# Column sums of the later modulation jobs: 32×32 Vector transposes and one reduction, finished by four small selector matmuls

A Trainium2 kernel in raw Bass, reviewed for correctness before it was run.

## The reference

~~~python
import jax, jax.numpy as jnp
from jax import lax
import numpy as np
D_MODEL = 1024
BATCH = 1
SEQ = 128
DEPTH = 2
DEC_BATCH = 1
DEC_SEQ = 512
PAST_LEN = 128
GRID_W = 64
D_SSM = 1024
HEAD_DIM_SSM = 64
N_HEADS_SSM = D_SSM // HEAD_DIM_SSM
N_GROUPS_SSM = 4
D_STATE = 128
D_CONV = 5
SSD_CHUNK = 128
CONV_DIM = D_SSM + 2 * N_GROUPS_SSM * D_STATE
D_GMLP = 1024
N_GROUPS_GMLP = 8
GMLP_GROUP_DIM = D_GMLP // N_GROUPS_GMLP
GMLP_CHUNK = 128
IN_SIZES = (CONV_DIM, D_SSM, 2 * N_HEADS_SSM, D_GMLP, D_GMLP, D_GMLP, D_MODEL, D_MODEL)
D_IN = CONV_DIM + D_SSM + 2 * N_HEADS_SSM + 3 * D_GMLP + 2 * D_MODEL
EPS = 1e-6
kernel_name = 'hybrid_ssd_gmlp_diffusion_step'
def _split_points(sizes):
    pts, acc = [], 0
    for s in sizes[:-1]:
        acc += s
        pts.append(acc)
    return pts
def rms_norm(x, w):
    xf = x.astype(jnp.float32)
    y = xf * lax.rsqrt(jnp.mean(xf * xf, axis=-1, keepdims=True) + EPS)
    return (y * w.astype(jnp.float32)).astype(x.dtype)
def layer_norm(x, w, b):
    xf = x.astype(jnp.float32)
    mu = jnp.mean(xf, axis=-1, keepdims=True)
    xc = xf - mu
    y = xc * lax.rsqrt(jnp.mean(xc * xc, axis=-1, keepdims=True) + EPS)
    return (y * w.astype(jnp.float32) + b.astype(jnp.float32)).astype(x.dtype)
def _dwconv(x, w, b):
    y = lax.conv_general_dilated(x, w[:, None, :], window_strides=(1,), padding='SAME',
                                 dimension_numbers=('NWC', 'WIO', 'NWC'),
                                 feature_group_count=x.shape[-1])
    return y + b
def _grid_to_col_major(t, rows):
    b, l = t.shape[:2]
    rest = t.shape[2:]
    return t.reshape((b, rows, GRID_W) + rest).swapaxes(1, 2).reshape((b, l) + rest)
def _col_major_to_grid(t, rows):
    b, l = t.shape[:2]
    rest = t.shape[2:]
    return t.reshape((b, GRID_W, rows) + rest).swapaxes(1, 2).reshape((b, l) + rest)
def _segsum(a):
    cs = jnp.cumsum(a, axis=-1)
    diff = cs[..., :, None] - cs[..., None, :]
    t = a.shape[-1]
    mask = jnp.tril(jnp.ones((t, t), dtype=bool))
    return jnp.where(mask, diff, -jnp.inf)
def _ssd_scan(x, dt, a, b_mat, c_mat, h0):
    bsz, l, h, p = x.shape
    n = b_mat.shape[-1]
    rep = h // b_mat.shape[2]
    nc = l // SSD_CHUNK
    bh = jnp.repeat(b_mat, rep, axis=2).reshape(bsz, nc, SSD_CHUNK, h, n)
    chh = jnp.repeat(c_mat, rep, axis=2).reshape(bsz, nc, SSD_CHUNK, h, n)
    xc = (x * dt[..., None]).reshape(bsz, nc, SSD_CHUNK, h, p)
    a_dt = (dt * a).reshape(bsz, nc, SSD_CHUNK, h).transpose(0, 3, 1, 2)
    a_cum = jnp.cumsum(a_dt, axis=-1)
    lmat = jnp.exp(_segsum(a_dt))
    y_diag = jnp.einsum('bclhn,bcshn,bhcls,bcshp->bclhp', chh, bh, lmat, xc)
    decay_states = jnp.exp(a_cum[..., -1:] - a_cum)
    states = jnp.einsum('bcshn,bhcs,bcshp->bchpn', bh, decay_states, xc)
    states = jnp.concatenate([h0[:, None], states], axis=1)
    chunk_decay = jnp.exp(_segsum(jnp.pad(a_cum[..., -1], ((0, 0), (0, 0), (1, 0)))))
    new_states = jnp.einsum('bhzc,bchpn->bzhpn', chunk_decay, states)
    states_in, final = new_states[:, :-1], new_states[:, -1]
    y_off = jnp.einsum('bclhn,bchpn,bhcl->bclhp', chh, states_in, jnp.exp(a_cum))
    return (y_diag + y_off).reshape(bsz, l, h, p), final
def _ssd_branch(xbc_raw, dt_raw, z, h0, conv_w, conv_b, dt_bias, a_log, d_skip, ssm_norm_w, rows):
    col_major = rows is not None
    if col_major:
        xbc_raw = _grid_to_col_major(xbc_raw, rows)
        dt_raw = _grid_to_col_major(dt_raw, rows)
    xbc = jax.nn.silu(_dwconv(xbc_raw, conv_w, conv_b))
    bsz, l, _ = xbc.shape
    xs, bm, cm = jnp.split(xbc, [D_SSM, D_SSM + N_GROUPS_SSM * D_STATE], axis=-1)
    f32 = jnp.float32
    xs = xs.reshape(bsz, l, N_HEADS_SSM, HEAD_DIM_SSM).astype(f32)
    bm = bm.reshape(bsz, l, N_GROUPS_SSM, D_STATE).astype(f32)
    cm = cm.reshape(bsz, l, N_GROUPS_SSM, D_STATE).astype(f32)
    dt = jax.nn.softplus(dt_raw.astype(f32).reshape(bsz, l, 2, N_HEADS_SSM) + dt_bias.astype(f32))
    a = -jnp.exp(a_log.astype(f32))
    h0 = h0.astype(f32)
    y_f, h_f = _ssd_scan(xs, dt[:, :, 0], a[0], bm, cm, h0[:, 0])
    y_b, h_b = _ssd_scan(jnp.flip(xs, 1), jnp.flip(dt[:, :, 1], 1), a[1],
                         jnp.flip(bm, 1), jnp.flip(cm, 1), h0[:, 1])
    y = y_f + jnp.flip(y_b, 1) + d_skip.astype(f32)[:, None] * xs
    y = y.reshape(bsz, l, D_SSM).astype(z.dtype)
    if col_major:
        y = _col_major_to_grid(y, rows)
    y = rms_norm(y * jax.nn.silu(z), ssm_norm_w)
    return y, jnp.stack([h_f, h_b], axis=1)
def _gmlp_branch(u_raw, v_raw, z, ln_w, ln_b, w_sp, b_sp):
    u = jax.nn.gelu(u_raw)
    v = layer_norm(jax.nn.gelu(v_raw), ln_w, ln_b)
    bsz, l, _ = v.shape
    vg = v.reshape(bsz, l // GMLP_CHUNK, GMLP_CHUNK, N_GROUPS_GMLP, GMLP_GROUP_DIM)
    s = jnp.einsum('gts,bnsgc->bntgc', w_sp, vg) + b_sp.T[None, None, :, :, None]
    return u * s.reshape(bsz, l, D_GMLP) * jax.nn.silu(z)
def _layer(x, mod, h0, lw, rows):
    (w_in, norm_w, conv_w, conv_b, dt_bias, a_log, d_skip, ssm_norm_w, w_out_m,
     sgu_ln_w, sgu_ln_b, w_sp, b_sp, w_out_g, w_out) = lw
    shift, scale, gate = jnp.split(mod, 3, axis=-1)
    h = rms_norm(x, norm_w) * (1 + scale[:, None]) + shift[:, None]
    proj = h @ w_in
    xbc_raw, z_m, dt_raw, u_raw, v_raw, z_g, gl_m, gl_g = jnp.split(
        proj, _split_points(IN_SIZES), axis=-1)
    y_m, h_fin = _ssd_branch(xbc_raw, dt_raw, z_m, h0, conv_w, conv_b, dt_bias, a_log,
                             d_skip, ssm_norm_w, rows)
    y_g = _gmlp_branch(u_raw, v_raw, z_g, sgu_ln_w, sgu_ln_b, w_sp, b_sp)
    merged = jax.nn.sigmoid(gl_m) * (y_m @ w_out_m) + jax.nn.sigmoid(gl_g) * (y_g @ w_out_g)
    return x + gate[:, None] * (merged @ w_out), h_fin
def setup_inputs(seed: int = 0) -> dict:
    key = jax.random.key(seed)
    ks = jax.random.split(key, 24)
    nrm = jax.random.normal
    f32 = jnp.float32
    dt_lo = CONV_DIM + D_SSM
    dt_hi = dt_lo + 2 * N_HEADS_SSM
    w_in = nrm(ks[5], (DEPTH, D_MODEL, D_IN), f32) * D_MODEL ** -0.5
    w_in = w_in.at[:, :, dt_lo:dt_hi].multiply(0.1)
    dt_init = jnp.exp(jax.random.uniform(ks[8], (DEPTH, 2, N_HEADS_SSM), f32,
                                         np.log(1e-3), np.log(1e-1)))
    dt_bias = dt_init + jnp.log(-jnp.expm1(-dt_init))
    return {
        'x_prompt': nrm(ks[0], (BATCH, SEQ, D_MODEL), f32),
        'x_sample': nrm(ks[1], (DEC_BATCH, DEC_SEQ, D_MODEL), f32),
        'state_ssm': 0.5 * nrm(ks[2], (DEC_BATCH, DEPTH, 2, N_HEADS_SSM, HEAD_DIM_SSM, D_STATE), f32),
        'c': nrm(ks[3], (DEC_BATCH, D_MODEL), f32),
        'c_ctx': nrm(ks[4], (D_MODEL,), f32),
        'w_ada': nrm(ks[6], (DEPTH, D_MODEL, 3 * D_MODEL), f32) * 0.5 * D_MODEL ** -0.5,
        'b_ada': 0.01 * nrm(ks[7], (DEPTH, 3 * D_MODEL), f32),
        'norm_w': 1.0 + 0.1 * nrm(ks[9], (DEPTH, D_MODEL), f32),
        'w_in': w_in,
        'conv_w': nrm(ks[10], (DEPTH, D_CONV, CONV_DIM), f32) * D_CONV ** -0.5,
        'conv_b': 0.01 * nrm(ks[11], (DEPTH, CONV_DIM), f32),
        'dt_bias': dt_bias,
        'a_log': jnp.log(jax.random.uniform(ks[12], (DEPTH, 2, N_HEADS_SSM), f32, 1.0, 16.0)),
        'd_skip': 1.0 + 0.1 * nrm(ks[13], (DEPTH, N_HEADS_SSM), f32),
        'ssm_norm_w': 1.0 + 0.1 * nrm(ks[14], (DEPTH, D_SSM), f32),
        'w_out_m': nrm(ks[15], (DEPTH, D_SSM, D_MODEL), f32) * D_SSM ** -0.5,
        'sgu_ln_w': 1.0 + 0.1 * nrm(ks[16], (DEPTH, D_GMLP), f32),
        'sgu_ln_b': 0.1 * nrm(ks[17], (DEPTH, D_GMLP), f32),
        'w_sp': nrm(ks[18], (DEPTH, N_GROUPS_GMLP, GMLP_CHUNK, GMLP_CHUNK), f32) * GMLP_CHUNK ** -0.5,
        'b_sp': 1.0 + 0.1 * nrm(ks[19], (DEPTH, N_GROUPS_GMLP, GMLP_CHUNK), f32),
        'w_out_g': nrm(ks[20], (DEPTH, D_GMLP, D_MODEL), f32) * D_GMLP ** -0.5,
        'w_out': nrm(ks[21], (DEPTH, D_MODEL, D_MODEL), f32) * D_MODEL ** -0.5,
        'final_norm_w': 1.0 + 0.1 * nrm(ks[22], (D_MODEL,), f32),
    }
def reference(x_prompt, x_sample, state_ssm, c, c_ctx, w_ada, b_ada, norm_w, w_in, conv_w,
              conv_b, dt_bias, a_log, d_skip, ssm_norm_w, w_out_m, sgu_ln_w, sgu_ln_b,
              w_sp, b_sp, w_out_g, w_out, final_norm_w):
    rows = x_sample.shape[1] // GRID_W
    h_ctx = x_prompt
    h_lat = x_sample
    h0_ctx = jnp.zeros((x_prompt.shape[0], 2, N_HEADS_SSM, HEAD_DIM_SSM, D_STATE), jnp.float32)
    silu_c = jax.nn.silu(c)
    silu_cctx = jax.nn.silu(c_ctx)[None, :]
    ctx_states = []
    for i in range(DEPTH):
        lw = (w_in[i], norm_w[i], conv_w[i], conv_b[i], dt_bias[i], a_log[i], d_skip[i],
              ssm_norm_w[i], w_out_m[i], sgu_ln_w[i], sgu_ln_b[i], w_sp[i], b_sp[i],
              w_out_g[i], w_out[i])
        mod_ctx = silu_cctx @ w_ada[i] + b_ada[i]
        mod_lat = silu_c @ w_ada[i] + b_ada[i]
        h_ctx, st = _layer(h_ctx, mod_ctx, h0_ctx, lw, None)
        ctx_states.append(st.astype(x_prompt.dtype))
        h_lat, _ = _layer(h_lat, mod_lat, state_ssm[:, i], lw, rows if i % 2 == 1 else None)
    new_state_ssm = jnp.stack(ctx_states, axis=1)
    y_prompt = rms_norm(h_ctx, final_norm_w)
    y_sample = rms_norm(h_lat, final_norm_w)
    return (y_prompt, y_sample, new_state_ssm)
_drawn_inputs = setup_inputs
def setup_inputs(seed=0):
    import zlib
    import numpy as np
    out = dict(_drawn_inputs(seed))
    spreads = {}
    factors = {'conv_b': 2.886,
     'd_skip': 12.576,
     'sgu_ln_w': 5.518,
     'sgu_ln_b': 4.897,
     'b_sp': 5.325,
     'ssm_norm_w': 2.768}
    for name, (base, spread) in spreads.items():
        noise = np.random.default_rng([zlib.crc32(name.encode()), seed]).standard_normal(out[name].shape)
        drawn = base * np.exp(spread * noise) if base else spread * noise
        out[name] = __import__('jax').numpy.asarray(drawn.astype(out[name].dtype))
    for name, factor in factors.items():
        out[name] = (out[name] * factor).astype(out[name].dtype)
    return out
~~~

## The kernel before

This version passed the check below.

Parts that the change does not touch are left out, as marked.

~~~python
from contextlib import ExitStack
import concourse.bass as bass
from concourse import mybir
P = 128
DEPTH, DM = 2, 1024
KC = DM // P
CTX, LAT = 128, 512
TOK = CTX + LAT
HALF = TOK // 2
GW, GH = 64, LAT // 64
NCH = TOK // P
NH, HD, NG = 16, 64, 4
HPG = NH // NG
GC = HPG * HD
TAPS = 5
PAD = TAPS // 2
CW = CTX + PAD + LAT
LAT0 = CTX + PAD
RAW = CW + 2 * PAD
PITCH = (RAW + 7) // 8 * 8
NCONV = 16
EPS = 1e-6
NT = NCONV + 8 + 16 + 8 + 32 + 8
N_TILES = 1 + NT
LAST = ((0, 3), (3, 5))
LAST_KS = (((0, 3), (3, 5), (5, 8)), ((0, 2), (2, 4), (4, 6), (6, 8)))
V_AT = (3, 4, 9, 10, 15, 16, 22, 23)
CONV_AT = tuple(p for p in range(24) if p not in V_AT)
T_UZ, T_G, T_ZM, T_M, T_OUT = 24, 40, 56, 64, 80
GLM_AT = (T_M, T_M + 1) + tuple(T_M + 2 * j for j in range(2, 8))
OM_AT = (T_M + 2, T_M + 3) + tuple(T_M + 2 * j + 1 for j in range(2, 8))
RAWT = NRAW = 3
DTG = 4
WQ = 4
KS = [k + KC // 2 * half for k in range(KC // 2) for half in (0, 1)]
# ... lines 36 to 53 left out
ACC_USES = accumulator_uses()
# ... lines 55 to 68 left out
ALU = mybir.AluOpType
ACT = mybir.ActivationFunctionType
AXX = mybir.AxisListType.X
A_UNITS = [(c, g) for g in range(NG) for c in range(NCH)]
B_UNITS = [(c, g) for c in range(NCH) for g in range(NG)]
NU = len(A_UNITS)
A_AT = [(18 + a, 2) for a in range(7)] + [(25 + a // 3, 2 + 3 * (a % 3)) for a in range(14)]
X_AT = [(p + 2, 4) for p in CONV_AT[8:14]] + [(24, 3), (24, 6)]
V_BANK = (1, 1, 3, 1)
PBB_AT = (26, 8)
SP_AT = [(29, 4), (30, 4), (31, 4), (33, 4), (35, 4), (37, 4), (38, 6), (39, 6)]
B_AT = [divmod(8 * T_G + 6 * b, 8) for b in range(NU + 2)]
B_AT = [(T_G - 2, 4), (T_G - 1, 8)] + [(p, k + 1) for p, k in B_AT[2:]]
STANDS = sorted([(at, "a", n) for n, at in enumerate(A_AT)] + [(at, "x", n) for n, at in enumerate(X_AT)]
# ... lines 83 to 86 left out
JOBS_FIRST = [(0, q, h) for h in (0, 1) for q in (1, 0)]
NF = len(JOBS_FIRST)
JOBS_LATER = [(0, 2, 0), (0, 2, 1)] + [(1, q, h) for q in (1, 0, 2) for h in (0, 1)]
ADA_AT = [[T_ZM + 3, T_ZM + 5, T_ZM + 7] + [T_M + n for n in range(17)] + [T_OUT + n + 1 for n in range(4)],
          [T_M + n + 1 for n in range(8)]]
ADA_BASE = (0, 24)
JOB_AT = [{T_M + 2: 1, T_M + 6: 2, T_M + 10: 3, T_M + 14: 4, T_OUT + 1: 5, T_OUT + 5: 6}, {T_M + 6: 7, T_M + 10: 8}]
# ... lines 94 to 111 left out
class Chain:
# ... lines 113 to 118 left out
    def wait(self, n=None):
        self.eng.wait_ge(self.sem, self.n if n is None else n)
    def link(self, ins):
        self.mark(ins)
        self.wait()
def build(nc, xT, wts, wada, cT, bada, normw, finalw, ssmw, convw, dtb, alog, dskip, lnw, lnb,
          wsp, bsp, h0, yT, st_out, x_mid, cum_dram):
    ctx = ExitStack()
    mga_dram = nc.dram_tensor("mga_dram", (P, KC, TOK), F32, kind="Internal").ap()
    xf_dram = nc.dram_tensor("xf_dram", (P, KC, TOK), F32, kind="Internal").ap()
    ex_dram = nc.dram_tensor("ex_dram", (DEPTH, NG, 2, HPG, TOK), F32, kind="Internal").ap()
    pos = [1152]
    def region(nbytes):
        at = pos[0]
        pos[0] += (nbytes + 31) // 32 * 32
# ... lines 134 to 137 left out
    def new(name, shape, dt=F32):
        n = 4
        for s in shape[1:]:
            n *= s
        return place(name, shape, region(n), dt)
    ACTB = KC * TOK * 4
    h_hi = new("h_hi", [P, KC, TOK], F32R)
    r_hl = region(ACTB)
    h_lo = place("h_lo", [P, KC, TOK], r_hl, F32R)
    h_pre = place("h_pre", [P, KC, TOK], r_hl)
    w_st = new("w_st", [P, 2, KC * P])
    w_hi = new("w_hi", [P, 2, KC * P], F32R)
    w_lo = new("w_lo", [P, 2, KC * P], F32R)
    r_v = region(ACTB)
    v_tok = place("v_tok", [P, KC, NCH, P], r_v)
    yg_hi = place("yg_hi", [P, KC, TOK], r_v, F32R)
    mg = place("mg", [P, KC, TOK], r_v)
    xf = place("xf", [P, KC, TOK], r_v)
    mh_lo = place("mh_lo", [P, KC, TOK], r_v, F32R)
    r_uz = region(KC * (TOK + 2) * 4)
    p_lo = place("p_lo", [P, KC, TOK + 2], r_uz, F32R)
    uz = place("uz", [P, KC, TOK], r_uz)
    yg_lo = place("yg_lo", [P, KC, TOK], r_uz, F32R)
    mga = place("mga", [P, KC, TOK], r_uz)
    r_r = region(ACTB)
    mh_hi = place("mh_hi", [P, KC, TOK], r_r, F32R)
    r_x = region(ACTB)
    x_tok = place("x_tok", [P, NCH, DM], r_x)
    xr = place("xr", [P, KC, TOK], r_x)
    r_bc = region(8 * CW * 4)
    bc = place("bc", [P, 8, CW], r_bc)
    ym_lo = place("ym_lo", [P, KC, TOK], r_bc, F32R)
    p_hi = place("p_hi", [P, KC, TOK + 2], r_bc, F32R)
    r_t = region(ACTB)
    ym_hi = place("ym_hi", [P, KC, TOK], r_t, F32R)
    raw = place("raw", [P, 2, PITCH], r_t)
# ... lines 174 to 181 left out
    gm = place("gm", [P, 2, 2, P], r_t + 16384)
    yab = place("yab", [P, 2, GC], r_t + 18432)
    scan_tmp = place("scan_tmp", [P, DM], r_t + 4096)
    wsp_sb = place("wsp_sb", [P, 8, P], r_t + 8192)
    pbb = place("pbb", [P, 8, P], r_t + 12288)
    ctx_st = place("ctx_st", [P, 2 * GC], r_t + 18432)
    r_wp = region(8 * DM)
    ada_st = place("ada_st", [P, 2, 2, 512], r_wp)
    ada_pre = place("ada_pre", [P, 4 * NF - 1, 2, 512], r_v)
    r_c = region(5 * TOK * 4)
    c_buf = [place(f"c_buf{i}", [P, TOK], r_c + i * TOK * 4) for i in range(5)]
    dtw = place("dtw", [P, KC, 32], r_c + TOK * 4)
    xw = place("xw", [P, 2, 2, HPG, HD], r_c + 2 * TOK * 4)
    bt = place("bt", [P, 2, P], r_c + 2 * TOK * 4 + 4096)
    dtx = place("dtx", [P, 4, NCH, 32], r_uz)
    cum_bc = [place(f"cum_bc{i}", [P, 2, HPG, P], at) for i, at in enumerate((r_t + 4096, r_c + 2 * TOK * 4))]
    r_a0, r_a1 = region(4096), region(4096)
    ada_row = place("ada_row", [P, 2, 512], r_a1)
    ada_acc = [place(f"ada_acc{i}", [P, 2, 512], at) for i, at in enumerate((r_a0, r_a1))]
    st_at = [r_r + i * 4096 for i in range(5)] + [r_wp, r_wp + 4096, r_a0]
    states = [place(f"states{i}", [P, DM], at) for i, at in enumerate(st_at)]
    tm = place("tm", [P, NCH, 64], r_a1)
    ex = place("ex", [P, 4, NCH, NH], r_a1 + 1280)
    ncf = place("ncf", [P, NCH, NH], r_a1 + 2560)
    ebs = place("ebs", [P, NCH, NH], r_a1 + 2880)
    r_cum = region(TOK * 4)
    cum_t = place("cum_t", [80, TOK], r_cum)
    ex_bc = [place(f"ex_bc{i}", [P, 2, GC], at) for i, at in enumerate((r_cum, region(2 * GC * 4)))]
    ssq = place("ssq", [P, TOK], r_cum)
    tri = new("tri", [P, 2, P])
    maskb = new("maskb", [P, P])
    ident = new("ident", [P, P])
    ones = new("ones", [P, P])
    c_sb = new("c_sb", [P, KC, 2])
    sc = new("sc", [P, 2, KC, 2])
    mods = new("mods", [P, DEPTH * 3, 2, KC])
    amul = new("amul", [P, DEPTH, 2, KC])
    bada_sb = new("bada_sb", [P, DEPTH * 3, KC])
    normw_sb = new("normw_sb", [P, DEPTH, KC])
    finalw_sb = new("finalw_sb", [P, KC])
    ssmw_sb = new("ssmw_sb", [P, DEPTH, KC])
    convw_sb = new("convw_sb", [P, DEPTH, NCONV, TAPS + 1])
    dtb_sb = new("dtb_sb", [P, DEPTH])
    ea = new("ea", [32, DEPTH])
    ea_diag = new("ea_diag", [32, DEPTH, 32])
    ea_bc = new("ea_bc", [P, DEPTH, 32])
    dskip_sb = new("dskip_sb", [P, DEPTH, NH])
    lnw_sb = new("lnw_sb", [P, DEPTH, KC])
    bst = new("bst", [P, NCH, 12])
    mv = new("mv", [P, NCH, 2])
    rv = new("rv", [P, NCH, 1])
    rst = new("rst", [P, 2, NCH])
    eps_sb = new("eps_sb", [P, 1])
    warm = new("warm", [P, 1])
    job_sum = new("job_sum", [P, 2, 4])
    lnb_sb = new("lnb_sb", [P, KC])
    bsh = new("bsh", [P, RAWT + 1, 2])
    sel = new("sel", [P, 32])
    acc = [ctx.enter_context(nc.psum_tensor(f"acc{i}", [P, 2, 512], F32)) for i in range(2)]
    X = [ctx.enter_context(nc.psum_tensor(f"X{i}", [P, 512], F32)) for i in range(4)]
    def sem(name):
        return ctx.enter_context(nc.semaphore(name))
    w_landed = [sem("w_landed0"), sem("w_landed1")]
    w_split, tile_done, w_go = sem("w_split"), sem("tile_done"), sem("w_go")
    acc_free = [sem("acc_free0"), sem("acc_free1")]
    consts_in, consts_made, x_in = sem("consts_in"), sem("consts_made"), sem("x_in")
    norm_in, x_half = sem("norm_in"), sem("x_half")
    x_stored, out_done, wsp_in = sem("x_stored"), sem("out_done"), sem("wsp_in")
    st_in, st_stored = sem("st_in"), sem("st_stored")
    ada_in = [sem("ada_in0"), sem("ada_in1")]
    ada_used, ada_mm = sem("ada_used"), sem("ada_mm")
    pre_in = [sem(f"pre_in{i}") for i in range(2 * NF)]
    row_mm, row_out, job_read = sem("row_mm"), sem("row_out"), sem("job_read")
    c_in, ct_ready, sc_ready = sem("c_in"), sem("ct_ready"), sem("sc_ready")
    sq_ready, sq_used, ssq_ready, stat_ready = sem("sq_ready"), sem("sq_used"), sem("ssq_ready"), sem("stat_ready")
    root_ready, rstd_ready, rbc_ready = sem("root_ready"), sem("rstd_ready"), sem("rbc_ready")
    hpre_ready, hhi_ready, h_ready = sem("hpre_ready"), sem("hhi_ready"), sem("h_ready")
    dte_arg, dte_ready = sem("dte_arg"), sem("dte_ready")
    dtu_ready, dtl_ready = sem("dtu_ready"), sem("dtl_ready")
    ea_ready, diag_ready, ea_mm = sem("ea_ready"), sem("diag_ready"), sem("ea_mm")
    tmT_ready, tm_ready, cum_mm = sem("tmT_ready"), sem("tm_ready"), sem("cum_mm")
    cum_stored, cum_in = sem("cum_stored"), [sem("cum_in0"), sem("cum_in1")]
    cumT_mm, cum_ready, ex_arg, ex_ready = sem("cumT_mm"), sem("cum_ready"), sem("ex_arg"), sem("ex_ready")
    pads_ready, cv_ready, cvt_ready, conv_done = sem("pads_ready"), sem("cv_ready"), sem("cvt_ready"), sem("conv_done")
    tp_ready, tp_out, ln_ready = sem("tp_ready"), sem("tp_out"), sem("ln_ready")
    bt_mm, bt_ready, xw_ready, s_mm, s_out = sem("bt_mm"), sem("bt_ready"), sem("xw_ready"), sem("s_mm"), sem("s_out")
    scan_done, vvar, vroot = sem("scan_done"), sem("vvar"), sem("vroot")
    fbg_ready, t_ready, d_ready, e_ready = sem("fbg_ready"), sem("t_ready"), sem("d_ready"), sem("e_ready")
    gm_ready, gb_ready = sem("gm_ready"), sem("gb_ready")
    m_ready, y_out = sem("m_ready"), sem("y_out")
    zt_ready = sem("zt_ready")
    pbb_mm, pbb_ready, sp_mm, sp_used = sem("pbb_mm"), sem("pbb_ready"), sem("sp_mm"), sem("sp_used")
    ya_ready, yghi_ready, yg_ready = sem("ya_ready"), sem("yghi_ready"), sem("yg_ready")
    y2_ready, ymhi_ready, ym_ready = sem("y2_ready"), sem("ymhi_ready"), sem("ym_ready")
    ry_ready, gt_ready, mg_ready, mhi_ready, mh_ready = sem("ry_ready"), sem("gt_ready"), sem("mg_ready"), sem("mhi_ready"), sem("mh_ready")
    amul_ready, rs_ready = sem("amul_ready"), sem("rs_ready")
    phi_ready, plo_ready, sh_ready = sem("phi_ready"), sem("plo_ready"), sem("sh_ready")
    part_ready, part_out, sum_ready = sem("part_ready"), sem("part_out"), sem("sum_ready")
    dtrow_ready, raw_ready = sem("dtrow_ready"), sem("raw_ready")
    sel_ready, v_made = sem("sel_ready"), sem("v_made")
    dtw_in, dts_ready, dt_done = sem("dtw_in"), sem("dts_ready"), sem("dt_done")
    last_half, last_out = sem("last_half"), sem("last_out")
    exr_ready, ex_stored, ex_in = sem("exr_ready"), sem("ex_stored"), [sem("ex_in0"), sem("ex_in1")]
    xf_stored, xf_in = [sem("xf_stored0"), sem("xf_stored1")], [sem("xf_in0"), sem("xf_in1")]
    fin_ready, mga_in, fw_ready = sem("fin_ready"), sem("mga_in"), sem("fw_ready")
    mga_out = [sem("mga_out0"), sem("mga_out1")]
    s_act, s_dve, s_pool = sem("s_act"), sem("s_dve"), sem("s_pool")
    def ada_first(n):
        return ada_pre[:, n, :, :] if n < 4 * NF - 1 else ada_st[:, 0, :, :]
    def job_rows(n):
        return acc[n][:, 0, :] if n < 2 else X[2][:, :]
    def acc_of(t):
        return acc[ACC_USES[t][0]]
    def f(ap):
        return ap.bitcast(F32)
    def chunk_off(c):
        return 0 if c == 0 else LAT0 + P * (c - 1)
    def xcols(pair, c):
        return pair[1][:, 0:P] if c == 0 else pair[0][:, P * (c - 1):P * c]
    def sq_base(n):
        return 7 * n - max(n - 1, 0) // 2
    def evacuated(eng, t):
        eng.wait_ge(acc_free[ACC_USES[t][0]], ACC_USES[t][1] + 1)
    def raw_buf(p):
# ... lines 306 to 314 left out
    def _(sp):
# ... lines 316 to 324 left out
        def ada(n):
            if n >= 2:
                sp.wait_ge(ada_used, n - 1)
            L, q, hf = JOBS_LATER[n // 4]
            sp.dma_start(ada_st[:, n % 2, :, :], wada[L, q, hf, n % 4, :, :, :]).then_inc(ada_in[n % 2], 16)
# ... lines 330 to 342 left out
        sp.dma_start(ea[:, :], alog).then_inc(norm_in, 16)
        for n in range(4 * NF):
            L, q, hf = JOBS_FIRST[n // 4]
            sp.dma_start(ada_first(n), wada[L, q, hf, n % 4, :, :, :]).then_inc(pre_in[n // 2], 16)
# ... lines 347 to 351 left out
        for t in range(2, DEPTH * NT):
# ... lines 353 to 359 left out
            if p == T_ZM + 1:
                sp.wait_ge(tile_done, L * NT + T_ZM)
                for half in xf_stored:
                    sp.wait_ge(half, 32 * KC // 2 * (L + 1))
                for i, k in enumerate((slice(0, KC // 2), slice(KC // 2, KC))):
                    sp.dma_start(xf[:, k, :], xf_dram[:, k, :]).then_inc(xf_in[i], 16)
            if p == T_ZM + 5:
# ... lines 367 to 385 left out
    def _(pool):
# ... lines 387 to 420 left out
        with pool.Fori(1, DEPTH * NT // 2) as i:
            for slot in range(2):
                split(slot, 16 * i + 16, 2 * i + slot - 1)
                split_hi(slot, 0)
                for q in range(WQ):
                    if q + 1 < WQ:
                        split_hi(slot, q + 1)
                    split_lo(slot, q, 2 * WQ * i + (base + WQ * slot + q + 1))
    @block.tensor
    def _(pe):
        mm = nc.tensor.matmul
        def acc_ready(t):
            at, n = ACC_USES[t]
            if n > 0:
                pe.wait_ge(acc_free[at], n)
        def v_tile(t, half, ready=None, hooks=()):
            j = V_AT.index(t % NT) // 2
            if half == 0:
                acc_ready(t)
                if j > 0:
                    pe.wait_ge(v_made, KC // 2 * (t // NT) + j)
                if j == 3:
                    pe.wait_ge(tp_out, 8 * (t // NT) + 6)
# ... lines 444 to 446 left out
            for i in range(KC // 2):
# ... lines 448 to 452 left out
                for c in range(NCH):
                    out = X[V_BANK[j]][:, 2 * P:4 * P] if c == NCH - 1 else \
                        a[:, c // 2, 2 * P * (c % 2):2 * P * (c % 2 + 1)]
                    for n, (w, x) in enumerate(((w_hi, h_hi), (w_lo, h_hi), (w_hi, h_lo))):
                        last = mm(out.rearrange("p (t n) -> p t n", t=2), x[:, k, P * c:P * (c + 1)],
                                  w[:, s, :].rearrange("p (t k n) -> p k t n", t=2, n=P)[:, i, :, :],
                                  start=(k == 0 and n == 0 and c % 2 == 0),
# ... lines 460 to 465 left out
        def tile(t, hi, lo, ready=None, hooks=(), more=0):
            acc_ready(t)
            for n, k in enumerate(KS):
                last = chunk(t, k, hi, lo, ready, more)
                if n == KC - 1:
# ... lines 471 to 476 left out
        def chunk(t, k, hi, lo, ready=None, more=0):
            a, s, cols = acc_of(t), t % 2, slice(k * P, (k + 1) * P)
            split_in(t, k)
            for n, (w, x) in enumerate(((w_hi, hi), (w_lo, hi), (w_hi, lo))):
                if ready is not None and n != 1:
                    pe.wait_ge(ready[n // 2], 8 * ready[2] + k + 1)
                for hf in range(2):
                    n1 = HALF + hf * more
                    last = mm(a[:, hf, 0:n1], w[:, s, cols], x[:, k, hf * HALF:hf * HALF + n1],
                              start=(k == 0 and n == 0), stop=(k == KC - 1 and n == 2))
            return last
        def dt_part(L, half):
# ... lines 489 to 492 left out
            for hf, at, n, v in ((0, 0, CTX, 0), (0, CTX, HALF - CTX, 1), (1, 0, HALF, 1)):
                for j in range(DTG):
                    k = DTG * half + j
                    mm(a[32 * j:32 * j + 32, hf, at:at + n], dts[:, k, v, :], xr[:, k, hf * HALF + at:hf * HALF + at + n],
                       start=(half == 0 and at == 0), stop=(half == 1 and hf == 0 and at > 0))
        def dt_shift(L):
            a = acc_of(("dt", L))
            for k in range(KC):
                j = k % DTG
                last = mm(a[32 * j:32 * j + 32, 1, HALF:HALF + 2], dtw[:, k, :], mods[:, 3 * L, :, k],
                          start=False, stop=(k >= DTG))
            last.then_inc(dt_done, 1)
        def opening(hi, lo):
            ready = (hhi_ready, h_ready, 0)
            for k in range(KC // 2):
                chunk(0, k, hi, lo, ready)
                if k == 1:
                    first_mm(2)
            first_tp(2)
            first_mm(3)
            first_tp(3)
            dt_part(0, 1)
            pe.wait_ge(job_read, NF)
            dt_shift(0)
            for k in range(KC // 2, KC):
                last = chunk(0, k, hi, lo, ready)
            last.then_inc(tile_done, 1)
        def job_mm(n):
            pe.wait_ge(ada_used, 4 * n)
            pe.wait_ge(job_read, NF + n - 1)
            for v in range(2):
                for j in range(4):
                    last = nc.tensor.transpose(X[2 + v][:, P * j:P * (j + 1)], ada_acc[n % 2][:, v, P * j:P * (j + 1)],
                                               ident[:, :])
            last.then_inc(ada_mm, 1)
        def keep_pace(n):
            for _ in range(n):
                mm(acc[0][:, 1, 0:2 * P], ident[:, :], tri[:, :, :].rearrange("p d n -> p (d n)"), start=True, stop=True)
        def first_mm(n, ks=range(KC)):
            pe.wait_ge(sc_ready, 1)
            at = 4 * n
            if n == 2:
                pe.wait_ge(job_read, 1)
            if n == 3:
                pe.wait_ge(row_out, 3)
            for k in ks:
                j = k % DTG
                if j == 0:
                    pe.wait_ge(pre_in[(at + k // 2) // 2], 32)
                last = mm(job_rows(n)[32 * j:32 * j + 32, :], scp[:, k, :], ada_first(at + k // 2)[:, k % 2, :],
                          start=(k < DTG), stop=(k >= DTG))
            if k == KC - 1:
                last.then_inc(row_mm, 1)
        def first_tp(n):
            pe.wait_ge(row_out, n + 1)
            if n > 1:
                pe.wait_ge(job_read, n)
            for j in range(4):
                last = mm(X[min(2 + n, 3)][:, 0:8].rearrange("p (v j) -> p j v", v=2)[:, j, :],
                          ada_row[:, n % 2, P * j:P * (j + 1)], sel[:, 0:2], start=True, stop=True)
            last.then_inc(ada_mm, 1)
        def stat_mm(n):
            pe.wait_ge(ssq_ready, n + 1)
            for c in range(NCH):
                last = mm(X[0][:, c:c + 1], ssq[:, P * c:P * (c + 1)], ones[:, 0:1], start=True, stop=True)
            last.then_inc(stat_ready, 1)
        def stat_part(n):
            pe.wait_ge(ssq_ready, n + 1)
            for c in range(NCH):
                last = mm(X[0][:, c:c + 1], ssq[:, P * c:P * (c + 1)], ones[:, 0:1], start=True, stop=True)
            last.then_inc(part_ready, 1)
        def stat_last(n):
            pe.wait_ge(part_out, n // 2)
            pe.wait_ge(sq_ready, 8 * n + KC)
            for c in range(NCH):
                last = mm(X[0][:, 8 + c:9 + c], c_buf[3][:, P * c:P * (c + 1)], ones[:, 0:1], start=True, stop=True)
            last.then_inc(stat_ready, 1)
        def last_tile(t, hi, lo):
            acc_ready(t)
            a, s = acc_of(t), t % 2
            for part, (c0, c1) in enumerate(LAST):
                rows = slice(P * c0, P * c1)
                for at, k in enumerate(KS):
                    if part == 0:
                        split_in(t, k)
                    cols = slice(k * P, (k + 1) * P)
                    for n, (w, x) in enumerate(((w_hi, hi), (w_lo, hi), (w_hi, lo))):
                        last = mm(a[:, part, 0:P * (c1 - c0)], w[:, s, cols], x[:, k, rows],
                                  start=(k == 0 and n == 0), stop=(k == KC - 1 and n == 2))
                    if part == 1 and at == 0:
# ... lines 583 to 590 left out
        def last_sums(part):
            pe.wait_ge(part_out, DEPTH)
            pe.wait_ge(sq_ready, 8 * 2 * DEPTH + KC + part)
            for c in range(*LAST[part]):
                last = mm(X[0][:, 8 + c:9 + c], c_buf[3][:, P * c:P * (c + 1)], ones[:, 0:1], start=True, stop=True)
            last.then_inc(stat_ready, 1)
        def last_bc(part):
            pe.wait_ge(rstd_ready, 2 * DEPTH + 1 + part)
            c0, c1 = LAST[part]
            for c in range(c0, c1):
                last = nc.tensor.transpose(X[1 + part][:, P * (c - c0):P * (c - c0 + 1)],
                                           rst[:, 1, c:c + 1].broadcast_to([P, P]), ident[:, :])
            last.then_inc(rbc_ready, 1)
        def stat_bc(n):
            pe.wait_ge(rstd_ready, n + 1)
            for c in range(NCH):
                last = nc.tensor.transpose(xcols((X[0], X[1]), c), rst[:, 1, c:c + 1].broadcast_to([P, P]), ident[:, :])
            last.then_inc(rbc_ready, 1)
        def transposes(src, n):
            if n > 1:
                pe.wait_ge(tp_out, n - 1)
            for c in range(NCH):
                last = nc.tensor.transpose(xcols((X[0], X[1]), c), src(c), ident[:, :])
            last.then_inc(tp_ready, 1)
        def dt_transposes(L):
            pe.wait_ge(dtrow_ready, L + 1)
            for c in range(NCH):
                last = mm(X[2][:, 32 * c:32 * (c + 1)], c_buf[0][:, P * c:P * (c + 1)], sel[:, :],
                          start=True, stop=True)
            if L == 0:
# ... lines 621 to 624 left out
            if L == 0:
                pe.wait_ge(diag_ready, 1)
                mm(X[3][:, 0:32 * DEPTH], ones[0:32, :], ea_diag[:, :, :].rearrange("p l h -> p (l h)"),
                   start=True, stop=True).then_inc(ea_mm, 1)
        def dt_cums2(L):
            pe.wait_ge(tm_ready, L + 1)
# ... lines 631 to 641 left out
        def a_burst(L, a):
            if a > 0:
# ... lines 644 to 649 left out
                if a == 1:
                    pe.wait_ge(v_made, KC // 2 * L + V_BANK.index(3) + 1)
                s = (a - 1) % 2
                cols = slice(0, GC) if c == 1 else slice(GC, 2 * GC) if c == NCH - 1 else slice(0, 2 * GC)
                mm(X[3][:, cols], bt[:, s, :], xw[:, s, :, :, :].rearrange("p d h w -> p (d h w)")[:, cols],
                   start=True, stop=True).then_inc(s_mm, 1)
            if a < NU:
                c, g = A_UNITS[a]
                off = chunk_off(c)
                if a == 0:
                    pe.wait_ge(cum_ready, L + 1)
                nc.tensor.transpose(X[2][:, 0:P], bc[:, g, off:off + P], ident[:, :]).then_inc(bt_mm, 1)
        def b_burst(L, b):
            base = NU * L
# ... lines 664 to 690 left out
            if b < NU:
# ... lines 692 to 697 left out
                mm(X[2][:, 0:P], bc[:, g, off:off + P], bc[:, 4 + g, off:off + P],
                   start=True, stop=True).then_inc(fbg_ready, 1)
        def pbb_products(L):
            pe.wait_ge(wsp_in, 48 * (L + 1))
            pe.wait_ge(tp_out, 8 * (L + 1))
            pe.wait_ge(v_made, KC // 2 * (L + 1))
            for i in range(2):
                last = mm(X[i][:, :], ones[:, :], wsp_sb[:, 4 * i:4 * i + 4, :].rearrange("p g n -> p (g n)"),
# ... lines 706 to 717 left out
        pe.wait_ge(consts_made, 1)
        pe.wait_ge(sel_ready, 1)
        keep_pace(17)
        first_mm(0, range(DTG))
# ... lines 722 to 732 left out
        for L in range(DEPTH):
            T0 = L * NT
            h = (h_hi, h_lo)
            def x_transposes(j):
                pe.wait_ge(conv_done, NCONV * L + 9 + j)
                if X_AT[j][0] > V_AT[-1]:
                    pe.wait_ge(v_made, KC // 2 * (L + 1))
                transposes(lambda c: xo[:, j % 2, chunk_off(c):chunk_off(c) + P], 8 * L + j + 1)
            def stand(what, n):
# ... lines 742 to 792 left out
    def _(act):
        own = Chain(act, s_act)
        A = nc.scalar.activation
# ... lines 796 to 836 left out
        def row_copy(n):
            act.wait_ge(row_mm, n + 1)
            if n >= 2:
                act.wait_ge(ada_mm, n - 1)
            A(ada_row[:, n % 2, :], job_rows(n), ACT.Copy).then_inc(row_out, 1)
        act.wait_ge(x_half, 16)
# ... lines 843 to 850 left out
        for L in range(DEPTH):
# ... lines 852 to 867 left out
            if L == 0:
# ... lines 869 to 874 left out
                row_copy(3)
                act.wait_ge(job_read, NF)
                for k in range(KC // 2, KC):
                    h_high(k)
# ... lines 879 to 946 left out
            for p in range(T_UZ):
# ... lines 948 to 950 left out
                if p in V_AT:
                    j, half = divmod(V_AT.index(p), 2)
                    if half == 1:
# ... lines 954 to 957 left out
                        A(v_tok[:, g, NCH - 1, :], X[V_BANK[j]][:, 2 * P:4 * P].rearrange("p (g n) -> p g n", n=P),
                          ACT.Gelu_apprx_tanh).then_inc(v_made, 1)
                    if L > 0 and p == RAWT + 1:
                        conv_tanh(NRAW - 1)
# ... lines 962 to 990 left out
                if i == 9:
                    act.dma_start(lnb_sb[:, :], lnb[L:L + 1, :].rearrange("l (k p) -> p (l k)", p=P),
                                  allow_slow_non_contiguous=True).then_inc(wsp_in, 16)
                    act.dma_start(states[0][:, :], h0[L, 0, :, :]).then_inc(st_in, 16)
                    act.dma_start(states[2 * (NCH - 2) + 1][:, :], h0[L, 1, :, :]).then_inc(st_in, 16)
# ... lines 996 to 1106 left out
            for j in range(8):
                if L == DEPTH - 1 and j == 7:
                    for part, (c0, c1) in enumerate(LAST):
                        rows = slice(P * c0, P * c1)
                        act.wait_ge(last_out, part + 1)
# ... lines 1112 to 1131 left out
                    final_weight(j, slice(0, TOK))
                if L < DEPTH - 1:
                    act.wait_ge(amul_ready, L + 3)
                    for v, cols in ((0, slice(0, CTX)), (1, slice(CTX, TOK))):
                        last = A(p_hi[:, j, cols], xr[:, j, cols], ACT.Copy, scale=amul[:, L + 1, v, j:j + 1])
                    last.then_inc(phi_ready, 1)
                    if j == 6:
                        act.wait_ge(job_read, 10)
                        A(p_hi[:, :, TOK:TOK + 2], mods[:, 3 * (L + 1), :, :].rearrange("p v k -> p k v"), ACT.Copy)\
                            .then_inc(sh_ready, 1)
            if L < DEPTH - 1:
                act.dma_start(x_mid, xr[:, :, :]).then_inc(x_stored, 16)
    @block.vector
    def _(dve):
        own = Chain(dve, s_dve)
        TT, STT, TS = nc.vector.tensor_tensor, nc.vector.scalar_tensor_tensor, nc.vector.tensor_scalar
        def free(t, ins):
            ins.then_inc(acc_free[ACC_USES[t][0]], 1)
        def per_head(ap, w):
            return ap.unsqueeze(2).broadcast_to([P, ap.shape[1], w])
        def ada(n):
            job, part = n // 4, n % 4
            src = ada_st[:, n % 2, :, :]
            dve.wait_ge(ada_in[n % 2], 16 * ((n - 4) // 2 + 1))
            if part == 0 and job >= 3:
                dve.wait_ge(ada_mm, NF + job - 2)
            if part > 0:
                dve.wait_ge(ada_used, n - 4)
            for kk in range(2):
                k = 2 * part + kk
                for v in range(2):
                    o, w, s = ada_acc[job % 2][:, v, :], src[:, kk, :], sc[:, 1, k, v:v + 1]
                    ins = TS(o, w, s, None, ALU.mult) if k == 0 else \
                        STT(out=o, in0=w, scalar=s, in1=o, op0=ALU.mult, op1=ALU.add)
                    if kk == 1 and v == 1:
                        ins.then_inc(ada_used, 1)
                    else:
                        own.mark(ins)
                if kk == 0:
                    own.wait()
        def job_out(n):
            L, q, hf = (JOBS_FIRST + JOBS_LATER)[n]
            dve.wait_ge(ada_mm, n + 1)
            cols = slice(4 * hf, 4 * hf + 4)
            total = X[min(2 + n, 3)][:, 0:8].rearrange("p (v j) -> p v j", v=2)
            if n >= NF:
                total = job_sum[:, :, :]
                for v in range(2):
                    last = nc.vector.tensor_reduce(total[:, v, :], X[2 + v][:, :].rearrange("p (j n) -> p j n", n=P),
                                                   AXX, ALU.add)
                own.link(last)
            TT(mods[:, 3 * L + q, :, cols], total,
               bada_sb[:, 3 * L + q, cols].unsqueeze(1).broadcast_to([P, 2, 4]), ALU.add).then_inc(job_read, 1)
            dve.wait_ge(job_read, n + 1)
            if q == 1 and (n < NF or hf == 1):
                k0, k1 = (4 * hf, 4 * hf + 4) if n < NF else (0, KC)
                STT(out=amul[:, L, :, k0:k1], in0=mods[:, 3 * L + 1, :, k0:k1], scalar=1.0,
                    in1=normw_sb[:, L, k0:k1].unsqueeze(1).broadcast_to([P, 2, k1 - k0]),
                    op0=ALU.add, op1=ALU.mult).then_inc(amul_ready, 1)
                dve.wait_ge(amul_ready, hf + 1 if n < NF else 3)
        def add_square(n, k):
            dve.wait_ge(sq_ready, 8 * n + k + 1)
            src = c_buf[2 + k % 2][:, :]
            ins = nc.vector.tensor_copy(ssq[:, :], src) if k == 0 else TT(ssq[:, :], ssq[:, :], src, ALU.add)
            if k < KC - (1 if n % 2 or n == 0 else 2):
                ins.then_inc(sq_used, 1)
                dve.wait_ge(sq_used, sq_base(n) + k + 1)
            else:
                ins.then_inc(ssq_ready, 1)
        def rstd(n):
            dve.wait_ge(root_ready, n + 1)
            nc.vector.reciprocal(rst[:, 1, :], rst[:, 0, :]).then_inc(rstd_ready, 1)
        dve.wait_ge(consts_made, 1)
        nc.vector.tensor_reduce(sel[:, :], ident[:, :].rearrange("p (j r) -> p r j", r=32), AXX, ALU.add)\
            .then_inc(sel_ready, 1)
        for at in (32, 64):
            own.mark(nc.vector.memset(dtb_sb[at:2 * at, :], 0.0))
        own.mark(nc.vector.memset(scp[:, :, :], 0.0))
        dve.wait_ge(ct_ready, 1)
        own.link(STT(out=sc[:, 1, :, :], in0=sc[:, 0, :, :], scalar=1.0, in1=c_sb[:, :, :], op0=ALU.add, op1=ALU.mult))
        own.link(TS(sc[:, 1, :, :], sc[:, 1, :, :], 0.5, None, ALU.mult))
        nc.vector.tensor_copy(scp[:, :, 0:2], sc[:, 1, :, :]).then_inc(sc_ready, 1)
        for k in range(KC):
            add_square(0, k)
# ... lines 1216 to 1223 left out
        for L in range(DEPTH):
            T0 = L * NT
            for at in (0, PAD + CTX, RAW - PAD):
                last = nc.vector.memset(raw[:, :, at:at + PAD], 0.0)
            last.then_inc(pads_ready, 1)
            SEG = ((0, slice(0, CTX), X[1][:, 0:CTX]), (1, slice(CTX, TOK), X[0][:, 0:LAT]))
# ... lines 1230 to 1240 left out
            def unscaled(p):
# ... lines 1242 to 1249 left out
                else:
                    nc.vector.tensor_copy(bsh[:, p, :], cols)
                if p == 1:
                    dve.wait_ge(raw_ready, NRAW * (L - 1) + 1)
# ... lines 1254 to 1256 left out
            if L == 0:
                dve.wait_ge(rbc_ready, 1)
                for half in range(2):
                    k0 = KC // 2 * half
                    if half == 1:
                        dve.wait_ge(ea_ready, 1)
                        for d in range(DEPTH):
                            last = TS(ea_diag[:, d, :], ident[0:32, 0:32], ea[:, d:d + 1], None, ALU.mult)
                        last.then_inc(diag_ready, 1)
                        job_out(2)
# ... lines 1267 to 1440 left out
            def y_unit(u):
# ... lines 1442 to 1452 left out
                else:
                    nc.vector.tensor_copy(yf, y).then_inc(y_out, 1)
            def b_unit(b):
                if 1 <= b <= NU:
# ... lines 1457 to 1485 left out
            for what, n in order_dve():
                if what == "a":
                    a_unit(n)
                elif what == "bn":
                    if n == 0:
                        dve.wait_ge(v_made, KC // 2 * (L + 1))
                    for hf in range(2):
                        ins = nc.vector.bn_stats(bst[:, n, 6 * hf:6 * hf + 6], v_tok[:, 4 * hf:4 * hf + 4, n, :])
# ... lines 1494 to 1646 left out
        def last_rstd(part):
# ... lines 1648 to 1650 left out
            dve.wait_ge(root_ready, 2 * DEPTH + 1 + part)
            nc.vector.reciprocal(rst[:, 1, c0:c1], rst[:, 0, c0:c1]).then_inc(rstd_ready, 1)
        def last_scale(part, n):
            (c0, c1), (k0, k1) = LAST[part], LAST_KS[part][n]
# ... lines 1655 to 1675 left out
def kernel(**inputs):
# ... lines 1677 to 1716 left out
    aps = {k: nc.dram_tensor(f"in_{k}", v.shape, F32, kind="ExternalInput").ap() for k, v in ins.items()}
    yT = nc.dram_tensor("yT", (P, KC, TOK), F32, kind="ExternalOutput").ap()
    st = nc.dram_tensor("st", (DEPTH, 2, P, DM), F32, kind="ExternalOutput").ap()
    x_mid = nc.dram_tensor("x_mid", (P, KC, TOK), F32, kind="Internal").ap()
    cum_dram = nc.dram_tensor("cum_dram", (DEPTH, 2 * NH, TOK), F32, kind="Internal").ap()
# ... lines 1722 to 1727 left out
~~~

## The change

The later modulation jobs leave per-partition partial products in `ada_acc`, which must be summed over the 128 partitions and turned into a column layout. Eight full PE transposes into two PSUM banks plus two long PSUM reductions are replaced. The Vector engine now transposes 32×32 blocks into the idle accumulator and reduces each block row into a 32-value `job_part`. The PE then adds the four quadrants with `sel` into eight columns of X[2]. `job_part` borrows the slot of `ex_bc[1]`, and a new semaphore `sums_made` hands the result to the PE.

~~~diff
--- before.py
+++ after.py
@@ -205,9 +205,11 @@
     ncf = place("ncf", [P, NCH, NH], r_a1 + 2560)
     ebs = place("ebs", [P, NCH, NH], r_a1 + 2880)
     r_cum = region(TOK * 4)
     cum_t = place("cum_t", [80, TOK], r_cum)
-    ex_bc = [place(f"ex_bc{i}", [P, 2, GC], at) for i, at in enumerate((r_cum, region(2 * GC * 4)))]
+    r_ex = region(2 * GC * 4)
+    ex_bc = [place(f"ex_bc{i}", [P, 2, GC], at) for i, at in enumerate((r_cum, r_ex))]
+    job_part = place("job_part", [P, 2, 16], r_ex)
     ssq = place("ssq", [P, TOK], r_cum)
     tri = new("tri", [P, 2, P])
     maskb = new("maskb", [P, P])
     ident = new("ident", [P, P])
@@ -232,9 +234,8 @@
     rv = new("rv", [P, NCH, 1])
     rst = new("rst", [P, 2, NCH])
     eps_sb = new("eps_sb", [P, 1])
     warm = new("warm", [P, 1])
-    job_sum = new("job_sum", [P, 2, 4])
     lnb_sb = new("lnb_sb", [P, KC])
     bsh = new("bsh", [P, RAWT + 1, 2])
     sel = new("sel", [P, 32])
     acc = [ctx.enter_context(nc.psum_tensor(f"acc{i}", [P, 2, 512], F32)) for i in range(2)]
@@ -277,9 +278,9 @@
     amul_ready, rs_ready = sem("amul_ready"), sem("rs_ready")
     phi_ready, plo_ready, sh_ready = sem("phi_ready"), sem("plo_ready"), sem("sh_ready")
     part_ready, part_out, sum_ready = sem("part_ready"), sem("part_out"), sem("sum_ready")
     dtrow_ready, raw_ready = sem("dtrow_ready"), sem("raw_ready")
-    sel_ready, v_made = sem("sel_ready"), sem("v_made")
+    sel_ready, v_made, sums_made = sem("sel_ready"), sem("v_made"), sem("sums_made")
     dtw_in, dts_ready, dt_done = sem("dtw_in"), sem("dts_ready"), sem("dt_done")
     last_half, last_out = sem("last_half"), sem("last_out")
     exr_ready, ex_stored, ex_in = sem("exr_ready"), sem("ex_stored"), [sem("ex_in0"), sem("ex_in1")]
     xf_stored, xf_in = [sem("xf_stored0"), sem("xf_stored1")], [sem("xf_in0"), sem("xf_in1")]
@@ -517,14 +518,14 @@
             for k in range(KC // 2, KC):
                 last = chunk(0, k, hi, lo, ready)
             last.then_inc(tile_done, 1)
         def job_mm(n):
-            pe.wait_ge(ada_used, 4 * n)
+            pe.wait_ge(sums_made, n)
             pe.wait_ge(job_read, NF + n - 1)
-            for v in range(2):
-                for j in range(4):
-                    last = nc.tensor.transpose(X[2 + v][:, P * j:P * (j + 1)], ada_acc[n % 2][:, v, P * j:P * (j + 1)],
-                                               ident[:, :])
+            sums = job_part[:, :, :].rearrange("p v (j b) -> p b v j", b=4)
+            for b in range(4):
+                last = mm(X[2][32 * b:32 * b + 32, 0:8].rearrange("p (v j) -> p v j", v=2), sel[:, :], sums[:, b, :, :],
+                          start=True, stop=True)
             last.then_inc(ada_mm, 1)
         def keep_pace(n):
             for _ in range(n):
                 mm(acc[0][:, 1, 0:2 * P], ident[:, :], tri[:, :, :].rearrange("p d n -> p (d n)"), start=True, stop=True)
@@ -1152,10 +1153,10 @@
         def ada(n):
             job, part = n // 4, n % 4
             src = ada_st[:, n % 2, :, :]
             dve.wait_ge(ada_in[n % 2], 16 * ((n - 4) // 2 + 1))
-            if part == 0 and job >= 3:
-                dve.wait_ge(ada_mm, NF + job - 2)
+            if part == 0 and job > 1:
+                dve.wait_ge(sums_made, job - 1)
             if part > 0:
                 dve.wait_ge(ada_used, n - 4)
             for kk in range(2):
                 k = 2 * part + kk
@@ -1168,19 +1169,23 @@
                     else:
                         own.mark(ins)
                 if kk == 0:
                     own.wait()
+            if part == 3:
+                column_sums(job)
+        def column_sums(job):
+            dve.wait_ge(ada_used, 4 * job)
+            turned = ada_acc[1 - job % 2][:, :, :].rearrange("p v n -> p (v n)")
+            own.link(nc.vector.transpose(turned, ada_acc[job % 2][:, :, :].rearrange("p v n -> p (v n)")))
+            if job > 1:
+                dve.wait_ge(ada_mm, NF + job - 1)
+            nc.vector.tensor_reduce(job_part[:, :, :], turned.rearrange("p (v b r) -> p v b r", v=2, r=32), AXX, ALU.add)\
+                .then_inc(sums_made, 1)
         def job_out(n):
             L, q, hf = (JOBS_FIRST + JOBS_LATER)[n]
             dve.wait_ge(ada_mm, n + 1)
             cols = slice(4 * hf, 4 * hf + 4)
-            total = X[min(2 + n, 3)][:, 0:8].rearrange("p (v j) -> p v j", v=2)
-            if n >= NF:
-                total = job_sum[:, :, :]
-                for v in range(2):
-                    last = nc.vector.tensor_reduce(total[:, v, :], X[2 + v][:, :].rearrange("p (j n) -> p j n", n=P),
-                                                   AXX, ALU.add)
-                own.link(last)
+            total = X[min(2 + n, 3) if n < NF else 2][:, 0:8].rearrange("p (v j) -> p v j", v=2)
             TT(mods[:, 3 * L + q, :, cols], total,
                bada_sb[:, 3 * L + q, cols].unsqueeze(1).broadcast_to([P, 2, 4]), ALU.add).then_inc(job_read, 1)
             dve.wait_ge(job_read, n + 1)
             if q == 1 and (n < NF or hf == 1):
~~~

## The check

The check is the build for the chip, then a run in the instruction-level simulator with its race detector on. The run must end, and the outputs must be finite and agree with the reference within bounds. The ways it can end:

A. it passes
B. a data race: two accesses to the same memory (SBUF, PSUM or DRAM) that nothing orders, a PSUM bank conflict among them
C. a semaphore race: a wait that different increments can meet, or an increment or clear that is not ordered with a wait and can change what the wait sees
D. deadlock or hang: instructions wait on each other for ever, whether the build finds the cycle, the simulator stops, or the run times out
E. NaN or inf turns up in an output or on the way
F. wrong values: finite, but they differ from the reference by more than the check allows
G. a read of memory that was never written or still holds another tile's data, or an access out of bounds
H. the build refuses the kernel: no space, an operand or instruction that the hardware rules do not allow, or a check of the builder such as low-precision accumulation
I. the chip stops the program with an error

## The review, before the run

**Layout.** This is the likeliest source of wrong values. After the block transpose, `turned[32q+i, 32B+r] = acc[32q+r, 32B+i]`. Reducing over `r` gives `job_part[32q+i, v, B]`, where B runs over 16 blocks per `v`.

`sel` is `ident` summed over `j` in `"p (j r) -> p r j"`, so `sel[p, m]` is 1 where p % 32 = m. The matmul with `sel` stationary therefore adds the four quadrants. With `"p v (j b) -> p b v j"`, b=4, block B = 4j+b covers columns 128j+32b+i. The result lands at partition 32b+i, column 4v+j. This is the `[P, 2, 4]` order that `job_out` adds to `mods`. The Trainium skill's VectorE page says a DVE transpose gives independently transposed 32×32 blocks, which is what this needs.

**Accumulator reuse.** Job n accumulates in `ada_acc[n%2]` and turns into the other buffer.
- The other buffer held job n-1, whose only reader is now its own DVE transpose, closed by `own.link`.
- Job n+1 then overwrites `turned` after `dve.wait_ge(sums_made, job - 1)`, which is the reduce that read it.
- `ada_used` starts from DVE n=4, so it is exactly 4·job when a job ends. `dve.wait_ge(ada_used, 4 * job)` is right.

**Aliases of `r_a0`.** `states[7]` shares this slot. The first write is now job 1's transpose at T_M=64, where it used to be job 2 at 65. The last B entry is divmod(446, 8), in tile 55. The DVE's y units consume those PE products before T_M. In layer 1 the `h0` load into `states[7]` is issued by ACT, which has already waited `job_read` 10, so job 6's reads are past.

**Aliases of `r_a1`.** `tm`, `ex`, `ncf` and `ebs` live here. Job 6 now writes here at T_OUT+4. Layer 1's `tm` needs `dt_shift(1)`, which reads the shift rows of `mods` that job 6 finishes. That orders the two.

**`job_part` over `ex_bc[1]`.** 128 bytes fit in 2048.
- Layer 0's last use of `ex_bc[1]` is in the y units, before T_ZM.
- Layer 1's DMA into it depends on layer 1's decay values, hence on job 6's `job_read`, which follows `job_mm(6)`.
- Between jobs, `dve.wait_ge(ada_mm, NF + job - 1)` waits for the previous matmuls to have read it. Four `first_tp` plus one per job gives exactly that count.

**Deadlock.** `column_sums(n)` waits for `job_mm(n-1)`, which waits for `sums_made` n-1 and for `job_out` of job n-2. All of these come earlier.

| job | column sums | needs `job_mm` at |
|---|---|---|
| 2 | T_M+4 | T_M+2 |
| 3 | T_M+8 | T_M+6 |
| 4 | T_M+12 | T_M+10 |
| 5 | T_OUT | T_M+14 |
| 6 | T_OUT+4 | T_OUT+1 |
| 7 | T_M+4, layer 1 | T_OUT+5, layer 0 |
| 8 | T_M+8 | T_M+6 |

In the other direction, `job_mm(n)` already waited for `ada_used` 4n from the same DVE position. The wait adds no cycle.

**PSUM.** Each of the four matmuls has `start=True, stop=True` and writes one quadrant of X[2], so no group clears another. `first_mm` already writes at 32·j up to 96. All of columns 0:8 is written before `TT` reads it. The next job waits `job_read` NF+n-1, which that `TT` increments. X[3] simply drops out.

**Semaphores.** `sums_made` is raised only by the DVE, once per job, and each wait names an exact count. Removing one `own.link` from `job_out` is harmless because `Chain` counts while the program is built.

**Shapes and numerics.** The reduce takes [P,2,16,32] to [P,2,16] on the innermost axis, the form used for `sel`. The `TT` has one PSUM input. fp32 sums with 0/1 weights are only a reordering, and fp32 PE matmuls already serve the first jobs. SBUF use falls by 32 bytes.

**Least trusted place.** `nc.vector.transpose` on a [128, 1024] fp32 operand is not used in the code shown. A builder limit, or a different block convention, would break it. The borrowed `r_ex` slot comes next, because its DMA issue is in omitted lines.

A 86%, B 4%, C 1%, D 2%, E 0.5%, F 3%, G 0.5%, H 2.5%, I 0.5%.

Forecast: A

## The result

The version passed the check. It also gave the right result on a Trainium2 chip.

## An earlier try

An earlier version of this change failed with a data race:

~~~text
RaceCondition: Single-core race (core 0)
WRITE(ada_acc0_100) without proper synchronization with prior op READ(ada_acc0_100) which is DVE instruction #595, but this WRITE is only synchronized with DVE instructions through #594.
Prior Instruction I-15561 : DVE TensorReduce wait:S[s_dve]>=178 out=[dt.float32@job_part_117_set:[[32, 128], [1, 32]]] in=[dt.float32@ada_acc0_100_set:[[1024, 128], [32, 32], [1, 32]]] op=AluOpType.add axis=AxisListType.X  update:S[sums_made]++1
Current Instruction I-15565 : DVE TensorScalarPtr wait:S[ada_in0]>=48 out=[dt.float32@ada_acc0_100_set:[[1024, 128], [1, 512]]] in=[dt.float32@ada_st_86_set:[[2048, 128], [1, 512]], dt.float32@sc_124_set+16:[[32, 128], [1, 1]]] op0=AluOpType.mult reverse0=False op1=AluOpType.bypass reverse1=False apply_transpose=False is_tensor_scalar_addr=False is_scalar_tensor_tensor=False is_tensor_tensor_scan=False negate_second_output=False  update:S[s_dve]++1
~~~

From that version to this one:

~~~diff
--- before.py
+++ after.py
@@ -1148,18 +1148,20 @@
         TT, STT, TS = nc.vector.tensor_tensor, nc.vector.scalar_tensor_tensor, nc.vector.tensor_scalar
         def free(t, ins):
             ins.then_inc(acc_free[ACC_USES[t][0]], 1)
         def per_head(ap, w):
             return ap.unsqueeze(2).broadcast_to([P, ap.shape[1], w])
         def ada(n):
             job, part = n // 4, n % 4
             src = ada_st[:, n % 2, :, :]
             dve.wait_ge(ada_in[n % 2], 16 * ((n - 4) // 2 + 1))
+            if part == 0 and job > 1:
+                dve.wait_ge(sums_made, job - 1)
             if part > 0:
                 dve.wait_ge(ada_used, n - 4)
             for kk in range(2):
                 k = 2 * part + kk
                 for v in range(2):
                     o, w, s = ada_acc[job % 2][:, v, :], src[:, kk, :], sc[:, 1, k, v:v + 1]
                     ins = TS(o, w, s, None, ALU.mult) if k == 0 else \
                         STT(out=o, in0=w, scalar=s, in1=o, op0=ALU.mult, op1=ALU.add)
                     if kk == 1 and v == 1:
~~~

## Which parts matter

Each of these was run through the same check:

- the change without its part at lines 521 to 526 (from `pe.wait_ge(ada_used, 4 * n)`) of the kernel before: gave wrong values ("output 0 (1, 128, 1024): relative error 7.928e-01 (under 2e-2 is asked for); farthest at (0, 67, 225): -0.9007838368415833 for 7.098535537719727 / output 1 (1, 512, 1024): relative error 7.572e-01 (under 2e-2 is asked for); farthest at (0, 502, 889): -0.0579095222055912 for -7.063499450683594 / output 2 (1, 2, 2, 16, 64, 128): relative error 6.528e-01 (under 2e-2 is asked for); farthest at (0, 1, 0, 7, 5, 97): 0.11645351350307465 for 0.8915459513664246")

## Why

**The turned accumulator, reused by the next job.** This is the place the runs decide. `column_sums(job)` transposes into `ada_acc[1 - job % 2]`, and the reduce reads it last. The next job starts by overwriting that same buffer. Both instructions are on the Vector engine, but issue order alone does not satisfy the detector.

The earlier try lacked these lines and raced:

`if part == 0 and job > 1:`
`dve.wait_ge(sums_made, job - 1)`

The report's write waits `S[ada_in0]>=48`. In `ada(n)`, n = 8 gives `ada_in[0]` and 16·((8−4)//2+1) = 48. So the write is job 2, part 0, which goes to `ada_acc[0]`. The prior read is the reduce into `job_part`. For job 1, `turned` is `ada_acc[0]`. With the wait, job 2 needs `sums_made` ≥ 1, which that reduce raises. The two lines are the whole difference between the tries.

The removed `ada_mm` wait could not serve here. It began at job 3, and it guarded PE reads of the accumulator, which no longer exist.

**Transpose before reduce.** `own.link(nc.vector.transpose(...))` marks the transpose and waits for it. The VectorE page of the Trainium skill says the pipeline drain does not make a same-engine read-after-write safe. Dropping the link should bring a race on `turned`; not run.

**The borrowed slot `job_part`.** The PE reads it and the Vector engine rewrites it one job later. `dve.wait_ge(ada_mm, NF + job - 1)` orders the two: four `first_tp` increments, then one per finished job. `job_mm` in turn waits `sums_made` ≥ n. A wait one too high would ask for `job_mm(job)`. The Vector engine would then stop before the reduce for which the PE's `job_mm(job)` is waiting; not run. The code that issues the `ex_bc[1]` loads is left out, so the ordering against them rests on the clean detector run.

**PSUM.** `job_mm` writes X[2] only after `job_read` ≥ NF+n−1, which the previous `job_out` raises after reading. One increment on the last of four matmuls is enough, because the TensorE page of the skill says matmuls complete in program order.

**Layout.** The transpose is within 32×32 blocks. Row 32q+i of `job_part`, block B, holds the sum over the rows of quadrant q for column 32B+i. `sel` adds the four quadrants. `"p v (j b) -> p b v j"` with b = 4 sends column 128j+32b+i to partition 32b+i, column j, which is the layout `mods` needs. Swapping `(j b)` for `(b j)` should put sums in wrong columns; not run.

**Producer and consumer must change together.** With the old `job_mm` kept, the new `job_out` still reads `X[2][:, 0:8]`. The old transposes leave there the partial products of partitions 0 to 7 for the first 128 columns of v = 0, not sums. That run gave wrong values, with relative errors 7.928e-01, 7.572e-01 and 6.528e-01. It shows that the new matmuls carry the result.

**Not settled.** Only one part was left out in a run. Whether the `ada_mm` wait in `column_sums` or the changed wait in `job_mm` is needed was not tested apart. The use of `states[7]` and `tm` beside the new writes into the two accumulators is seen to be clean, but much of the code that orders it is left out.

## On a chip

The simulator pass leaves open whether the silicon's 32×32 Vector transpose of a [128, 1024] fp32 operand matches the model; the skill's transpose table gives only a bf16 case. The reported chip run gave the right result, which closes this for that run. It does not show that every order of engine timing was met, so the ordering still rests on the waits in the code.

## The review in hindsight

The forecast was right. The deciding step was under "Accumulator reuse": job n+1 overwrites `turned` "after `dve.wait_ge(sums_made, job - 1)`, which is the reduce that read it". That is the very wait whose absence made the earlier try race, and the review tied it to the right instruction instead of trusting the order of one engine's queue.

The layout derivation, block by block through `job_part`, `sel` and the rearrange, also held. So did the count of `ada_mm` as four plus one per job.

The least trusted place, `nc.vector.transpose` on a wide fp32 operand, proved sound; naming it was fair, as nothing shown used it before. Some claims are stated more firmly than the visible code allows, such as that the y units consume the PE products of `states[7]` before T_M and that layer 0 last uses `ex_bc[1]` before T_ZM, since most of those lines are left out.

## What to carry to other kernels

When work moves from one engine to another, list again who reads each buffer last: the old wait may guard a reader that has gone, while the next write must be ordered after the new reader, even where both are on one engine. In a ping-pong pair where the spare half becomes scratch, the next trip's first write must wait for the last read of that scratch. When a PSUM layout changes, change the producer and the consumer together; here one without the other ran to the end with wrong numbers.
